# A change to a kernel

A Trainium2 kernel in raw Bass. Each change is traced through the code before it is run; then its result is given, and at the end why.

## The inputs

From the reference program:

~~~python
D_MODEL = 2048
BATCH = 1
SEQ = 256
DEPTH = 2
GLA_H = 4
GLA_DK = 64
GLA_DV = 128
GLA_GATE_RANK = 16
GLA_GATE_TAU = 16.0
GLA_CHUNK = 16
SSD_DINNER = 512
SSD_HD = 64
SSD_H = SSD_DINNER // SSD_HD
SSD_G = 2
SSD_N = 128
SSD_CONV = 4
SSD_CONV_DIM = SSD_DINNER + 2 * SSD_G * SSD_N
SSD_CHUNK = 64
MLA_H = 4
MLA_NOPE = 128
MLA_ROPE = 64
MLA_QK = MLA_NOPE + MLA_ROPE
MLA_V = 128
MLA_Q_LORA = 384
MLA_KV_LORA = 128
DIL_H = 4
DIL_HD = 128
DIL_CONFIGS = ((128, 1), (512, 4), (2048, 16))
DIL_MAX_W = 2048
Q_BLOCK = 128
ROPE_THETA = 10000.0
EPS = 1e-6
D_MIX = GLA_H * GLA_DV + SSD_DINNER + MLA_H * MLA_V + DIL_H * DIL_HD
IN_WIDTHS = (GLA_H * GLA_DV, SSD_DINNER, MLA_H * MLA_V, DIL_H * DIL_HD,
             GLA_H * GLA_DK, GLA_H * GLA_DK, GLA_H * GLA_DV, GLA_GATE_RANK,
             SSD_CONV_DIM, SSD_H,
             MLA_Q_LORA, MLA_KV_LORA, MLA_ROPE,
             DIL_H * DIL_HD, DIL_H * DIL_HD, DIL_H * DIL_HD)
N_IN = sum(IN_WIDTHS)
def setup_inputs(seed: int = 0) -> dict:
    key = jax.random.key(seed)
    ks = jax.random.split(key, 24)
    def nrm(k, shape, scale):
        return jax.random.normal(k, shape, jnp.float32) * scale
    def gain(k, n):
        return 1.0 + nrm(k, (DEPTH, n), 0.02)
    x = nrm(ks[0], (BATCH, SEQ, D_MODEL), 1.0)
    offs = jax.random.randint(ks[1], (BATCH, 1), 0, SEQ, dtype=jnp.int32)
    positions = offs + jnp.arange(SEQ, dtype=jnp.int32)[None, :]
    dt0 = jnp.exp(jax.random.uniform(ks[2], (DEPTH, SSD_H), jnp.float32, math.log(1e-3), math.log(1e-1)))
    return {
        'x': x,
        'positions': positions,
        'ln_g': gain(ks[3], D_MODEL),
        'w_in': nrm(ks[4], (DEPTH, D_MODEL, N_IN), D_MODEL ** -0.5),
        'w_out': nrm(ks[5], (DEPTH, D_MIX, D_MODEL), D_MIX ** -0.5),
        'gla_gate_w2': nrm(ks[6], (DEPTH, GLA_GATE_RANK, GLA_H * GLA_DK), GLA_GATE_RANK ** -0.5),
        'gla_gate_b': nrm(ks[7], (DEPTH, GLA_H * GLA_DK), 0.1),
        'gla_norm_g': gain(ks[8], GLA_DV),
        'ssd_conv_w': nrm(ks[9], (DEPTH, SSD_CONV, SSD_CONV_DIM), SSD_CONV ** -0.5),
        'ssd_conv_b': nrm(ks[10], (DEPTH, SSD_CONV_DIM), 0.02),
        'ssd_dt_bias': dt0 + jnp.log(-jnp.expm1(-dt0)),
        'ssd_A_log': jnp.log(jax.random.uniform(ks[11], (DEPTH, SSD_H), jnp.float32, 1.0, 16.0)),
        'ssd_D': 1.0 + nrm(ks[12], (DEPTH, SSD_H), 0.1),
        'ssd_norm_g': gain(ks[13], SSD_DINNER),
        'mla_q_norm_g': gain(ks[14], MLA_Q_LORA),
        'mla_kv_norm_g': gain(ks[15], MLA_KV_LORA),
        'mla_w_uq': nrm(ks[16], (DEPTH, MLA_Q_LORA, MLA_H * MLA_QK), MLA_Q_LORA ** -0.5),
        'mla_w_ukv': nrm(ks[17], (DEPTH, MLA_KV_LORA, MLA_H * (MLA_NOPE + MLA_V)), MLA_KV_LORA ** -0.5),
        'mla_q_head_g': gain(ks[18], MLA_QK),
        'mla_k_head_g': gain(ks[19], MLA_QK),
        'dil_q_g': gain(ks[20], DIL_HD),
        'dil_k_g': gain(ks[21], DIL_HD),
    }
def setup_inputs(seed=0):
    import zlib
    import numpy as np
    out = dict(_drawn_inputs(seed))
    spreads = {}
    factors = {'gla_gate_b': 3.525,
     'gla_norm_g': 7.82,
     'ssd_conv_b': 3.194,
     'ssd_norm_g': 4.186,
     'mla_q_norm_g': 8.0,
     'mla_kv_norm_g': 8.0,
     'mla_q_head_g': 8.0,
     'mla_k_head_g': 8.0,
     'dil_q_g': 8.0,
     'dil_k_g': 8.0}
    for name, (base, spread) in spreads.items():
        noise = np.random.default_rng([zlib.crc32(name.encode()), seed]).standard_normal(out[name].shape)
        drawn = base * np.exp(spread * noise) if base else spread * noise
        out[name] = jnp.asarray(drawn.astype(out[name].dtype))
    for name, factor in factors.items():
        out[name] = (out[name] * factor).astype(out[name].dtype)
    return out
~~~

## The kernel

This version passes the check below. Parts that the changes do not touch are left out, as marked.

~~~python
from contextlib import ExitStack
import numpy as np
import concourse.bass as bass
from concourse import mybir
ALU = mybir.AluOpType
ACT = mybir.ActivationFunctionType
AX = mybir.AxisListType
F32 = mybir.dt.float32
F32R = mybir.dt.float32r
U8 = mybir.dt.uint8
I32 = mybir.dt.int32
P = 128
S, D, DEPTH = 256, 2048, 2
# ... lines 14 to 31 left out
GA, GB, GC, GD = range(4)
# ... lines 33 to 45 left out
GATE_ORDER = (GB, GA, GC, GD)
GATE_BLOCK = {}
for _g in GATE_ORDER:
    GATE_BLOCK[len(BLOCKS)] = _g
    BLOCKS.append(("gate", _g * WB, WB))
N_INB = len(BLOCKS)
OUT_BLOCK = {}
for _c in range(D // WB):
    OUT_BLOCK[len(BLOCKS)] = _c
    BLOCKS.append(("out", _c * WB, WB))
UK = 2
UPB = KT // UK
UNITS = len(BLOCKS) * UPB
U_OUT = N_INB * UPB
UNIT_AT = [0]
for _, _, _w in BLOCKS:
    for _ in range(UPB):
        UNIT_AT.append(UNIT_AT[-1] + P * UK * _w)
PROJ = [("q", k, MLA_H * MLA_QK) for k in range(MLA_QL // P)] + [("kv", MLA_QL // P, MLA_H * (MLA_NOPE + MLA_V))]
for _, _, _w in PROJ:
    UNIT_AT.append(UNIT_AT[-1] + P * _w)
Q_AT, KV_AT = 68, 72
STREAM = []
for _n in range(UNITS):
    STREAM.append(_n)
    STREAM += [UNITS + j for j, (_which, _, _) in enumerate(PROJ) if _n == {"q": Q_AT, "kv": KV_AT}[_which]]
PLACE = {_n: _g for _g, _n in enumerate(STREAM)}
PER_LAYER = len(STREAM)
RAW, SPLIT = 4, 4
assert PER_LAYER % RAW == 0 and PER_LAYER % SPLIT == 0
PIECES = [[(0, 1), (1, 2)] + [(k, k + 2) for k in range(2, KT, 2)]] + [[(k, k + 4) for k in range(0, KT, 4)]] * (DEPTH - 1)
PIECE_BASE = [sum(map(len, PIECES[:l])) for l in range(DEPTH + 1)]
WARM = 2
GLA_AT = 26
XDT_AT = 72
TURN_AT = 35
LEVELS = (64, 32, 16, 8, 4, 2, 1)
NEG = -1e30
C_ID, C_TRI, C_ONE, C_TRI2 = 0, 128, 256, 384
C_CZ, C_CM = 512, 640
C_DA = 768
C_DM = 1024
C_FR = 1280
NC = C_FR + DIL_HD // 2
def tables():
    c = np.zeros((P, NC), np.float32)
    i = np.arange(P)
    c[:, C_ID:C_ID + P] = i[:, None] == i[None, :]
    c[:, C_TRI:C_TRI + P] = i[:, None] <= i[None, :]
    c[:, C_ONE:C_ONE + P] = 1
    c[:, C_TRI2:C_TRI2 + P] = i[:, None] <= i[None, :]
    c[:, C_CM:C_CM + P] = np.where(i[None, :] <= i[:, None], 0, NEG)
    far = (P + i[:, None]) - np.arange(2 * P)[None, :]
    taps = sum(((far >= 0) & (far <= w) & (far % d == 0)).astype(np.float32) for w, d in DIL_CONFIGS)
    c[:, C_DA:C_DA + 2 * P] = np.where(taps > 0, 0, NEG)
    c[:, C_DM:C_DM + 2 * P] = taps
    half = DIL_HD // 2
    powers = np.float32(-np.log(10000.0)) * np.arange(half, dtype=np.float32) * np.float32(2.0 / DIL_HD)
    c[:, C_FR:] = np.exp(powers.astype(np.float64))
    m = np.zeros((P, 1 + len(LEVELS), P), np.uint8)
    m[:, 0] = i[:, None] == i[None, :]
    for n, b in enumerate(LEVELS):
        key, query = i[:, None], i[None, :]
        m[:, 1 + n] = (key // (2 * b) == query // (2 * b)) & (key % (2 * b) < b) & (query % (2 * b) >= b)
    return c, m.reshape(P, -1)
def unit_order(w_in, w_out, w_uq, w_ukv):
    blocks = [
        (w_out if kind == "out" else w_in)[:, k0 * P:(k0 + UK) * P, c0:c0 + w]
        .reshape(DEPTH, UK, P, w).transpose(0, 2, 1, 3).reshape(DEPTH, -1)
        for kind, c0, w in BLOCKS for k0 in range(0, KT, UK)]
    return np.concatenate(blocks + [w_uq.reshape(DEPTH, -1), w_ukv.reshape(DEPTH, -1)], axis=1)
PARAM_WIDTHS = {"gla_ng": 128, "ssd_ng": 512, "q_ng": 384, "kv_ng": 128, "q_hg": 192, "k_hg": 192, "dq_g": 128, "dk_g": 128,
                "dtb": 8, "alog": 8}
PARAM_NAMES = ("gla_norm_g", "ssd_norm_g", "mla_q_norm_g", "mla_kv_norm_g", "mla_q_head_g", "mla_k_head_g", "dil_q_g", "dil_k_g",
               "ssd_dt_bias", "ssd_A_log")
def parameter_rows(inputs):
    rows = np.concatenate([inputs[n] for n in PARAM_NAMES], axis=1)
    return np.ascontiguousarray(np.repeat(rows[:, None, :], P, axis=1))
def columns(ln_g, conv_w, conv_b, D_skip):
    D_skip = np.repeat(D_skip, SSD_HD, axis=1)
    return np.ascontiguousarray(np.concatenate([a.reshape(-1, P) for a in (ln_g, conv_w, conv_b, D_skip)]).T)
PE_AT = {"gla lr": 19, "gla z": 21}
for _n in range(8):
# ... lines 129 to 136 stand in the diff
               "gla level 0": ("act", "gla cross"), "gla out": ("dve", "gla o"),
               "ssd cum": ("dve", "ssd row"), "ssd gcol": ("act", "ssd gcol"), "ssd CB": ("dve", "ssd CB"), "ssd Y": ("dve", "ssd yT"),
               "mla cT": ("dve", "mla cT"), "mla rT": ("act", "mla rT")}
LAST_READER |= {f"gla level {n}": ("dve", f"gla merge {n}") for n in range(1, 8)}
LAST_READER |= {f"mla {w} {t}": ("act", f"mla {w} {t}") for w in ("q", "kv") for t in range(2)}
for _m in ("mla", "dil"):
    for _i in range(2):
        LAST_READER |= {f"{_m} S {_i}": ("dve", f"{_m} max {_i}"), f"{_m} PT {_i}": ("act", f"{_m} PT {_i}"),
                        f"{_m} O {_i}": ("dve", f"{_m} O {_i}")}
LAST_READER |= {f"yT {_j}": ("dve", f"yT {_j}") for _j in range(4)}
JOBS = list(PE_AT)
Y_TURN = {1: 97, 0: 100, 2: 107}
Y_SPLIT = [110, 112, 114, 117]
X_NEXT = {UNITS - 21: 0, UNITS - 13: 1, UNITS - 5: 2}
EVAC_AT = {(b + 1) * UPB + 2: b for b in range(1, N_INB)} | {14: 0}
X_LOAD = [6, 7, 8, 9]
X_STATS = [12, 13]
CONSTS_LOAD = 10
ROWS_LOAD = [60, 61, 62, 63]
PARAMS_LOAD = [20, 4]
ORDER = {
    "pe":
        "gla lr, gla z, gla level 0, gla level 1, gla level 2, gla level 3, gla level 4, gla level 5, "
        "gla level 6, gla level 7, gla out, ssd cum, ssd gcol, ssd CB, "
        "mla cT, ssd Y, mla rT, "
        "mla S 0, mla PT 0, mla S 1, mla O 0, mla PT 1, mla O 1, dil S 0, dil PT 0, dil S 1, dil O 0, "
        "dil PT 1, dil O 1, yT 3",
    "act":
        "x rs sum, evac 0, evac 1, gla lr, gla abs, gla exp, gla ln, evac 2, gla E 0, gla E 1, "
        "gla E 2, gla cross, gla E 3, gla E 4, evac 3, gla E 5, gla E 6, gla E 7, evac 4, ssd abs, ssd exp, "
        "ssd eA, ssd ln, conv 3 1, gla rs sum, conv 3 0, evac 5, ssd silu 1, "
        "mla crs sum, ssd gcol, evac 6, ssd silu 0, ssd exp 0, evac 7, mla cT, ssd xD, ssd exp 1, mla q 0, mla q 1, mla rs 0 sum, "
        "evac 8, mla kv 0, mla kv 1, mla rs 1 sum, dil rs 0 sum, evac 9, dil rs 1 sum, mla qT, mla rT, evac 10, "
        "mla P 0, ssd rs sum, mla PT 0, mla P 1, evac 11, dil qT, mla PT 1, dil P 0, dil PT 0, "
        "evac 12, dil P 1, dil PT 1, yT 0, yT 1, yT 2, evac 13, yT 3",
    "dve":
        "pad, gla turn, gla dots, gla zero 0, gla zero 1, gla la, gla scan 0, gla scan 1, gla D 0, gla D 1, gla W 0, gla D 2, gla W 1, gla D 3, "
        "gla W 2, gla merge 1, gla D 4, gla W 3, gla merge 2, gla D 5, gla W 4, gla merge 3, gla D 6, gla W 5, "
        "gla merge 4, gla D 7, gla W 6, gla merge 5, gla W 7, gla merge 6, ssd turn, gla merge 7, ssd dt0, ssd dt, "
# ... lines 176 to 183 stand in the diff
        "x rs mean, x rs, gla rs mean, gla rs, mla crs mean, mla crs, mla rs 0 mean, mla rs 0, mla rs 1 mean, "
        "mla rs 1, dil rs 0 mean, dil rs 0, dil rs 1 mean, dil rs 1, ssd rs mean, ssd rs",
}
ORDER = {e: names.split(", ") for e, names in ORDER.items()}
def build(nc, xT_d, x_d, pos_d, cols_d, w_d, params_d, gla_w2, gla_b,
          consts_d, masks_d, out_d):
    ctx = ExitStack()
    with ctx:
        def sb(name, shape, dt=F32):
            return ctx.enter_context(nc.sbuf_tensor(name, shape, dt))
        def sem(name):
            return ctx.enter_context(nc.semaphore(name))
        x = sb("x", [P, T, D])
        raw = sb("raw", [P, RAW, UK * WB])
        w_hi = sb("w_hi", [P, SPLIT, UK * WB], F32R)
        w_lo = sb("w_lo", [P, SPLIT, UK * WB], F32R)
        a_hi = sb("a_hi", [P, KT, S], F32R)
        a_lo = sb("a_lo", [P, KT, S], F32R)
        u = sb("u", [P, T, N_U])
        o = sb("o", [P, 4, T, WB])
        cst = sb("cst", [P, NC])
        lmask = sb("lmask", [P, 1 + len(LEVELS), P], U8)
        angle = sb("angle", [P, 2 * T * DIL_HD // 2])
        sc = sb("sincos", [P, 2, T, DIL_HD // 2])
        allp = sb("allp", [P, ROWS])
        cum_row = sb("cum_row", [P, S])
        row_d = nc.dram_tensor("ssd_rows", (SSD_H, S), F32, kind="Internal").ap()
        posi = sb("posi", [P, T], I32)
        posf = sb("posf", [P, T])
        param, at = {}, 0
        param_rows = sb("param_rows", [P, sum(PARAM_WIDTHS.values())])
        for k, n in PARAM_WIDTHS.items():
            param[k] = param_rows[:, at:at + n]
            at += n
        cT_hi = sb("cT_hi", [P, len(PROJ), S], F32R)
        cT_lo = sb("cT_lo", [P, len(PROJ), S], F32R)
        w2 = sb("w2", [P, 256])
        powers = sb("powers", [P, 17])
        eps, minus_half, log_scale = powers[:, 0:8], powers[:, 8:16], powers[:, 16:17]
        fold = sb("fold", [P, S * 4])
        st = sb("st", [P, 161])
        sth = sb("sth", [P, 64])
        ar = sb("arena", [P, 7704])
        def gain(l, k):
            return allp[:, l * KT + k:l * KT + k + 1]
        def tap_weight(l, j, f):
            c = CONV_W + (l * SSD_TAPS + j) * SSD_CT + f
            return allp[:, c:c + 1]
        def skip(l, f):
            c = SKIP + l * (SSD_DI // P) + f
            return allp[:, c:c + 1]
        def conv_bias(l, f):
            c = CONV_B + l * SSD_CT + f
            return allp[:, c:c + 1]
        ident = cst[:, C_ID:C_ID + P]
        tri = cst[:, C_TRI:C_TRI + P]
        ones = cst[:, C_ONE:C_ONE + P]
        tri_ones = cst[:, C_TRI:C_TRI + 2 * P]
        def one_row(rows):
            return cst[0:rows, C_ONE:C_ONE + 1].to_broadcast([rows, S])
        cmask = cst[:, C_CZ:C_CZ + 2 * P]
        dadd = cst[:, C_DA:C_DA + 2 * P]
        dmul = cst[:, C_DM:C_DM + 2 * P]
        def A(start, size, pat=None, **k):
            v = ar[:, start:start + size]
            return v.rearrange(pat, **k) if pat else v
        def two(v, n):
            return v.rearrange("p (a b) -> p a b", a=n)
        xT0 = u[:, 0, 0:KT * S].rearrange("p (k s) -> p k s", k=KT)
        alrT = A(7192, S)
        qT = o[:, 2, 0, :].rearrange("p (a s) -> p a s", a=2)
        kT = o[:, 2, 1, :].rearrange("p (a s) -> p a s", a=2)
        acc = o[:, 3].rearrange("p r (t a q) -> p r t a q", t=T, a=2)
        GT = two(A(0, 512), 2)
        Dl = [A(512, 512), A(1024, 512)]
        Wl = [A(1536, 512), A(2048, 512)]
        Ql = [A(6168 + 512 * i, 512, "p (r t a s) -> p r t a s", r=2, t=T, a=2) for i in range(2)]
        cross = A(2560, 512, "p (r a q) -> p r a q", r=2, a=2)
        la = two(A(3072, 512), 2)
        lt = two(A(3584, 512), 2)
# ... lines 264 to 269 left out
        SQUARES = {}
        OUT, BACK = {"mla k": 3, "ssd y": 6}, {"mla k": 6, "dil k": 8, "ssd y": 9}
        SQUARES["mla q"] = fold[:, :], A(3072, 1024), 79
        SQUARES["mla k"] = A(6656, 1024), A(1024, 1024), 83
        SQUARES["dil q"] = fold[:, :], u[:, 0, 0:1024], 90
        SQUARES["dil k"] = u[:, 1, 0:1024], A(6656, 1024), 92
        SQUARES["ssd x"] = A(3072, 1024), A(3072, 1024), 62
        for _j, _n in Y_TURN.items():
            SQUARES[f"y {_j}"] = A(_j * 1024, 1024), A(_j * 1024, 1024), _n
        SQUARES["ssd y"] = A(4096, 1024), A(4096, 1024), 81
# ... lines 280 to 284 left out
        def y_columns(j):
            if j in Y_TURN:
                return SQUARES[f"y {j}"][1].rearrange("p (i c a) -> p i c a", i=4, a=32)
# ... lines 288 to 301 left out
        Pb, PT = two(A(4096, 768), 2), two(A(4864, 768), 2)
# ... lines 303 to 315 left out
        mx, nm, sm, ri = stat(124, 4), stat(128, 4), (stat(132, 4), stat(140, 4)), stat(136, 4)
# ... lines 317 to 327 left out
        squares_out_done, squares_in = ({name: sem(name.replace(" ", "_") + end) for name in SQUARES} for end in ("_squares_out", "_squares_in"))
        squares_d = {name: nc.dram_tensor(name.replace(" ", "_") + "_squares", (P, 4 * S), F32, kind="Internal").ap() for name in SQUARES}
# ... lines 330 to 366 left out
        def _(sp):
            def squares_out(l, name):
                sp.wait_ge(*reached("dve", l)(f"{name} squares"))
                sp.dma_start(squares_d[name], SQUARES[name][0]).then_inc(squares_out_done[name], 16)
            def squares_back(l, name):
                sp.wait_ge(squares_out_done[name], 16 * (l + 1))
                if name == "mla k":
                    sp.wait_ge(*reached("dve", l)("mla rope"))
                if name == "dil k":
                    sp.wait_ge(*reached("dve", l)("dil rope 1"))
                away, to = squares_d[name].rearrange("(i b) (f c) -> f b i c", b=32, f=4), SQUARES[name][1]
# ... lines 378 to 381 left out
            for l in range(DEPTH):
                for g, n in enumerate(STREAM):
# ... lines 384 to 399 left out
                    for name, (_, _, at) in SQUARES.items():
# ... lines 401 to 404 left out
                    if n == PARAMS_LOAD[l]:
                        if l:
                            sp.wait_ge(*reached("dve", l - 1)(f"y {GB}"))
# ... lines 408 to 474 left out
        def _(pe):
# ... lines 476 to 487 left out
            for l in range(DEPTH):
# ... lines 489 to 626 left out
                def ssd_Y():
# ... lines 628 to 637 left out
                    last.then_inc(*signal("pe", "ssd Y"))
# ... lines 639 to 647 left out
                def projection(g, j):
                    which, k, cols = PROJ[j]
                    first = which == "kv" or k == 0
# ... lines 651 to 655 left out
                    ends = which == "kv" or k == MLA_QL // P - 1
# ... lines 657 to 673 left out
                def scores(m, i, q, rope):
                    pe.wait_ge(*act("mla rT" if rope else "dil qT"))
# ... lines 676 to 678 left out
                    k = SQUARES[f"{m} k"][1].rearrange("p (i h t a) -> p h t i a", i=4, h=4, t=T)
                    for r in range(2):
                        for t, (c0, c1, qs) in enumerate(parts):
                            last = pe.matmul(ps[:, r, c0:c1], q[:, 2 * i + r, qs], k[:, 2 * i + r, 0:t + 1],
                                             start=c0 == 0, stop=not rope and c0 == P)
                    if rope:
# ... lines 685 to 689 left out
                def probs_T(m, i):
# ... lines 691 to 695 left out
                    last.then_inc(*signal("pe", f"{m} PT {i}"))
                def values(m, i, v):
                    pe.wait_ge(*act(f"{m} PT {i}"))
                    ps = bank()
                    for r in range(2):
                        h, c = 2 * i + r, slice(r * P, (r + 1) * P)
                        hv = slice(h * P, (h + 1) * P)
                        pe.matmul(ps[:, 0, c], PT[:, r, 0:P], v[:, 0, hv], start=True, stop=True)
                        pe.matmul(ps[:, 1, c], PT[:, r, P:2 * P], v[:, 0, hv], start=True, stop=False)
                        last = pe.matmul(ps[:, 1, c], PT[:, r, 2 * P:3 * P], v[:, 1, hv], start=False, stop=True)
                    last.then_inc(*signal("pe", f"{m} O {i}"))
                def mla_rT():
                    pe.wait_ge(*dve("mla rope"))
                    rr = mrr.rearrange("p t (a b) d -> p t a (b d)", b=2)
                    heads_T("mla rT", lambda t, h: rr[:, t, h])
                run = {"gla lr": gla_lr, "gla z": gla_z,
                       "gla out": gla_out, "ssd cum": ssd_cum, "ssd gcol": ssd_gcol, "ssd CB": ssd_CB, "ssd Y": ssd_Y, "mla cT": mla_cT,
                       "mla rT": mla_rT}
                def stages(n):
                    for name in PE_AT:
# ... lines 716 to 728 left out
                        elif name.startswith("mla PT"):
                            probs_T("mla", i)
                        elif name.startswith("dil PT"):
                            probs_T("dil", i)
                        elif name.startswith("mla O"):
                            values("mla", i, mv)
                        elif name.startswith("dil O"):
# ... lines 736 to 755 left out
        def _(act_):
# ... lines 757 to 774 left out
            for l in range(DEPTH):
# ... lines 776 to 805 left out
                def evac(b):
# ... lines 807 to 814 left out
                    else:
# ... lines 816 to 818 left out
                        act_.wait_ge(*(used(l, UNITS + len(PROJ) - 1) if g == 0 else dve(f"gated {GB}" if g == 1 else f"y {GATE_ORDER[g - 1]}")))
# ... lines 820 to 882 left out
                def ssd_sq():
                    act_.wait_ge(*dve(f"gated {GB}"))
                    for t in range(T):
                        for g in range(SSD_G):
                            c = slice(g * 256, (g + 1) * 256)
                            last = A_(bsq[:, t, c], o[:, GB, t, c], ACT.Square, scale=256 ** -0.5, accum_out=bss[:, 2 * t + g:2 * t + g + 1])
# ... lines 889 to 908 left out
                def mla_kv(t):
                    act_.wait_ge(*used(l, UNITS + len(PROJ) - 1))
                    ps = pair_of(f"mla kv {t}").rearrange("p b (h c) -> p (b h) c", h=2)
                    A_(mqk[:, t, 4:8, 0:P], ps[:, :, 0:P], ACT.Copy)
                    A_(mqk[:, t, 4:8, P:MLA_QK], u[:, t, COL["ckr"]:COL["ckr"] + 64].unsqueeze(1).to_broadcast([P, 4, 64]), ACT.Copy)
                    A_(mv[:, t, :].rearrange("p (h c) -> p h c", h=4), ps[:, :, P:2 * P], ACT.Copy).then_inc(*signal("act", f"mla kv {t}"))
                def head_sums(m, i):
                    if m == "mla":
                        act_.wait_ge(*me("mla kv 1" if i else "mla q 1"))
                        buf, sq, total = mqk, msq, mss
                    else:
                        act_.wait_ge(*me("dil rs 0 sum" if i else "mla rs 1 sum"))
                        act_.wait_ge(*pe("ssd Y"))
# ... lines 922 to 927 left out
                def heads_T(name, to):
                    act_.wait_ge(squares_in[name], 16 * 4 * (l + 1))
                    act_.wait_ge(*dve("mla rope" if name == "mla q" else "dil rope 1"))
                    A_(to.rearrange("p h (t i a) -> p i (h t) a", t=T, i=4), SQUARES[name][1].rearrange("p (i c a) -> p i c a", i=4, a=32), ACT.Copy).then_inc(*signal("act", name + "T"))
                def mla_rT():
                    act_.wait_ge(*pe("mla rT"))
                    A_(mrT.rearrange("p a b s -> p (a b) s"), pair_of("mla rT").rearrange("p b (k s) -> p (b k) s", k=2), ACT.Copy).then_inc(*signal("act", "mla rT"))
                def probs(m, i):
                    act_.wait_ge(*dve(f"{m} nmax {i}"))
# ... lines 937 to 942 left out
                def probs_T(m, i):
                    act_.wait_ge(*pe(f"{m} PT {i}"))
                    A_(PT[:, :, :], pair_of(f"{m} PT {i}")[:, :, 0:384], ACT.Copy).then_inc(*signal("act", f"{m} PT {i}"))
                for place, n in enumerate(STREAM):
# ... lines 947 to 962 left out
                    if n == slot("mla rT"):
# ... lines 964 to 1006 left out
                    for i in range(2):
                        if n == slot(f"mla q {i}", 3 + i):
                            mla_q(i)
                        if n == slot(f"mla kv {i}", 3 + i):
# ... lines 1011 to 1023 left out
                    for m in ("mla", "dil"):
                        for i in range(2):
                            if n == slot(f"{m} S {i}"):
                                probs(m, i)
                            if n == slot(f"{m} PT {i}"):
# ... lines 1029 to 1035 left out
        def _(v):
# ... lines 1037 to 1062 left out
            for l in range(DEPTH):
# ... lines 1064 to 1084 left out
                def gated(g):
                    b = [k for k in GATE_BLOCK if GATE_BLOCK[k] == g][0]
                    v.wait_ge(*act(f"evac {b}"))
                    if g == GB:
                        v.wait_ge(squares_in["ssd y"], 16 * 4 * (l + 1))
                        TT(by_f(o[:, GB].rearrange("p t c -> p (t c)")), SQUARES["ssd y"][1].rearrange("p (f c b) -> p f c b", f=4, b=32),
                           by_f(gate.rearrange("p t c -> p (t c)")), ALU.mult).then_inc(*sig(f"gated {g}"))
                        return
                    v.wait_ge(*me({GA: "gla o", GC: "mla O 1", GD: "dil O 1"}[g]))
                    TT(o[:, g], o[:, g], gate, ALU.mult).then_inc(*sig(f"y {g}"))
                def y_squares(j):
                    v.wait_ge(*me(f"y {j}"))
                    v.wait_ge(*pe("mla S 1"))
                    turn_squares(SQUARES[f"y {j}"][0], o[:, j].rearrange("p t (k c) -> p t k c", k=4)).then_inc(*sig(f"y {j} squares"))
# ... lines 1099 to 1213 left out
                def ssd_x_squares():
                    v.wait_ge(*act("ssd silu 0"))
                    feature_squares(SQUARES["ssd x"][0], conv).then_inc(*sig("ssd x squares"))
                def ssd_xdt():
                    v.wait_ge(squares_in["ssd x"], 16 * 4 * (l + 1))
                    to = xdt.rearrange("p t (k e f b) -> p e f (t k) b", k=4, e=2, f=2)
                    rows = SQUARES["ssd x"][1].rearrange("p (e f c b) -> p e f c b", e=2, f=2, b=32)
# ... lines 1221 to 1242 left out
                def ssd_add():
                    v.wait_ge(*pe("ssd Y"))
                    v.wait_ge(*act("ssd xD"))
                    TT(bsq, bsq, pair_of("ssd Y"), ALU.add).then_inc(*sig("ssd yT"))
                def ssd_y_squares():
                    v.wait_ge(*me("ssd yT"))
                    feature_squares(SQUARES["ssd y"][0], ssd_yT).then_inc(*sig("ssd y squares"))
                def ssd_norm():
                    v.wait_ge(*pool("ssd rs"))
                    for t in range(T):
                        for g in range(SSD_G):
                            c = slice(g * 256, (g + 1) * 256)
                            last = STT(o[:, GB, t, c], o[:, GB, t, c], brs[:, 2 * t + g:2 * t + g + 1], param["ssd_ng"][:, c], ALU.mult, ALU.mult)
                    last.then_inc(*sig(f"y {GB}"))
# ... lines 1257 to 1274 left out
                def head_squares(name):
                    m, i = name[:3], "qkr".index(name[4])
                    if name == "dil q":
                        v.wait_ge(squares_out_done["mla q"], 16 * (l + 1))
                    if name == "mla q" and l:
                        v.wait_ge(squares_out_done["dil q"], 16 * l)
                    v.wait_ge(*me(f"mla n {i} 1" if m == "mla" else f"dil rope {i}"))
                    heads = (mqk if m == "mla" else dqk)[:, :, 4 * i:4 * i + 4, 0:P]
                    turn_squares(SQUARES[name][0], heads).then_inc(*sig(f"{name} squares"))
                def rope_products(name, after, x1, x2, tmp, nh, hd, step):
                    v.wait_ge(setup["act"], 1)
                    if name == "dil rope 0":
# ... lines 1287 to 1292 left out
                    TT(tmp[3], x1, s, ALU.mult).then_inc(*sig(name + " products"))
                def rope_sums(name, y1, y2, tmp):
                    v.wait_ge(*me(name + " products"))
                    TT(y1, tmp[0], tmp[1], ALU.subtract)
                    TT(y2, tmp[2], tmp[3], ALU.add).then_inc(*sig(name))
                def smax(m, i):
                    v.wait_ge(*pe(f"{m} S {i}"))
                    if (m, i) == ("mla", 0):
                        v.wait_ge(*me(f"gated {GB}"))
                    if i:
                        v.wait_ge(*pe(f"{m} PT {i - 1}"))
# ... lines 1304 to 1313 left out
                    TS(nm, mx, -SC[m], None, ALU.mult).then_inc(*sig(f"{m} nmax {i}"))
# ... lines 1315 to 1322 left out
                def out_heads(m, i):
# ... lines 1324 to 1327 left out
                    if (m, i) != ("mla", 0):
                        v.wait_ge(*me(f"{m} O 0" if i else "mla O 1"))
                    v.reciprocal(ri, sm[i]).then_inc(*sig(f"{m} ri {i}"))
                    v.wait_ge(*me(f"{m} ri {i}"))
                    v.wait_ge(*pe(f"{m} O {i}"))
                    ps = pair_of(f"{m} O {i}")
                    g = GC if m == "mla" else GD
                    for t in range(T):
                        for r in range(2):
                            h, j = 2 * i + r, 2 * r + t
                            last = TS(o[:, g, t, h * P:(h + 1) * P], ps[:, t, r * P:(r + 1) * P], ri[:, j:j + 1], None, ALU.mult)
                    last.then_inc(*sig(f"{m} O {i}"))
                for place, n in enumerate(STREAM):
# ... lines 1341 to 1359 left out
                        x_update(OUT_BLOCK[b], b % 2, used(l, (b + 1) * UPB - 1))
                    if 14 < n < 19:
                        gla_turn(n - 15)
                    if n == 19:
                        v.wait_ge(setup["pool"], 3)
                        gla_dots()
                    if n == 20:
                        gla_diagonal()
                    for i in range(2):
                        if n == 21 + i:
                            v.memset(Wl[i], 0.0)
                            v.memset(Ql[i].rearrange("p r t a s -> p (r t a s)"), 0.0).then_inc(*sig(f"gla zero {i}"))
                    if n == slot("gla z", 4):
                        gla_la()
                        for p in range(2):
                            gla_scan(p)
                    if n == GLA_AT:
                        gla_D(0)
                        gla_D(1)
                        gla_W(0)
                    for i in range(1, 8):
                        if n == PE_AT[f"gla level {i - 1}"] + 1:
                            if i < 7:
                                gla_D(i + 1)
                            gla_W(i)
                        if n == PE_AT[f"gla level {i}"] + 3:
                            gla_merge(i)
                    if TURN_AT <= n < TURN_AT + 8:
                        ssd_turn(*divmod(n - TURN_AT, 4))
                    if n == 45:
                        ssd_dt0()
                    if n == 47:
                        ssd_la()
                    for i in range(2):
                        for s in range(6):
                            if n == (54, 48)[i] + s:
                                conv_step(i, s)
                    if n == slot("gla out", 4):
                        gla_norm()
                    if n == slot("ssd cum"):
                        ssd_row()
                    if n == slot("ssd CB"):
                        ssd_CB()
                    for t in range(T):
                        if n == 60 + t:
                            mla_cn(t)
                    for g in range(2):
                        for h in range(4):
                            if n == (62 + h, 69 + h // 2)[g]:
                                ssd_E(g, h)
                        if n == (71, 73)[g]:
                            ssd_M(g)
                    if n == SQUARES["ssd x"][2]:
                        ssd_x_squares()
                    if n == XDT_AT:
                        ssd_xdt()
                    if n == 67:
                        mla_cT()
                    if n == slot("ssd Y"):
                        ssd_add()
                    for t in range(T):
                        if n == 77 + t:
                            head_norm("mla", 0, t)
                        if n == 81 + t:
                            head_norm("mla", 1, t)
                    if n == SQUARES["ssd y"][2]:
                        ssd_y_squares()
                    for name in ("mla q", "mla k"):
                        if n == SQUARES[name][2]:
                            head_squares(name)
                    if n == 83:
                        rope_products("mla rope", "mla n 1 1", mqk[:, :, :, P:P + 32], mqk[:, :, :, P + 32:P + 64], mtmp, 8, 32, 2)
                    if n == 84:
                        rope_sums("mla rope", mrr[:, :, :, 0:32], mrr[:, :, :, 32:64], mtmp)
                    for i in range(2):
                        b = dqk[:, :, 4 * i:4 * i + 4]
                        if n == 86 + i:
                            for t in range(T):
                                head_norm("dil", i, t)
                        if n == 88 + 2 * i:
# ... lines 1440 to 1448 stand in the diff
                                smax(m, i)
                                if m == "dil":
                                    taps(i)
                            if n == slot(f"{m} O {i}"):
                                out_heads(m, i)
                    if l + 1 < DEPTH and n in X_NEXT:
# ... lines 1455 to 1462 stand in the diff
                        gated(GA)
                    for j in Y_TURN:
                        if n == Y_TURN[j] and j != GC:
                            y_squares(j)
                    if n == 107:
                        gated(GC)
                        y_squares(GC)
                    if n == 115:
                        gated(GD)
                    if l + 1 < DEPTH and n == UNITS - 3:
                        xT_lo(0, l + 1)
            c = D - WB
            v.wait_ge(last_tile, 1)
            v.tensor_tensor(x[:, 0, c:], x[:, 0, c:], acc_ps[:, 1, 0], ALU.add).then_inc(x_updated, 1)
            v.wait_ge(*used(DEPTH - 1, UNITS - 1))
            for i in range(2):
                h = slice(i * WB // 2, (i + 1) * WB // 2)
                part = x[:, 1, c + h.start:c + h.stop]
                v.tensor_tensor(part, part, acc_ps[:, 1, 1, h], ALU.add).then_inc(x_updated, 1)
_INS = ["positions", "gla_gate_w2", "gla_gate_b"]
_OUTS = [((1, S, D), "float32")]
def kernel(**inputs):
    import concourse.bacc as _bacc
    from concourse.bass_utils import run_bass_kernel_spmd as _run
    consts, masks = tables()
    inputs = {n: np.asarray(a) for n, a in inputs.items()}
    given = {"xT": np.ascontiguousarray(inputs["x"].reshape(S, KT, P).transpose(2, 1, 0)), "x": np.ascontiguousarray(inputs["x"])}
    given |= {n: np.ascontiguousarray(inputs[n]) for n in _INS[:1]}
    given |= {"cols": columns(inputs["ln_g"], inputs["ssd_conv_w"], inputs["ssd_conv_b"], inputs["ssd_D"]),
              "weights": unit_order(inputs["w_in"], inputs["w_out"], inputs["mla_w_uq"], inputs["mla_w_ukv"]), "params": parameter_rows(inputs)}
    given |= {n: np.ascontiguousarray(inputs[n]) for n in _INS[1:]} | {"consts": consts, "masks": masks}
    nc = _bacc.Bacc("TRN2", target_bir_lowering=False, num_devices=1)
    arrays, args = {}, []
    for name, a in given.items():
        arrays[f"in_{name}_dram"] = a
        args.append(nc.dram_tensor(f"in_{name}_dram", a.shape, mybir.dt.from_np(a.dtype), kind="ExternalInput").ap())
    for i, (shape, dtype) in enumerate(_OUTS):
        args.append(nc.dram_tensor(f"out_{i}_dram", shape, mybir.dt.from_np(np.dtype(dtype)), kind="ExternalOutput").ap())
    build(nc, *args)
    r = _run(nc, [arrays], core_ids=[0])
    return r.results[0]["out_0_dram"]
~~~

## The check

Each version is built for the chip and then run in the instruction-level simulator with its race detector on. The run must end, and the outputs must be finite and agree with the reference within bounds. A version can fail by a data race, a semaphore race, a deadlock, NaN or inf, wrong values, a read of memory that it has not written, or a refusal by the build. The simulator fills memory that was never written with NaN and refuses most reads of bytes that still belong to an earlier tile. The race detector takes semaphore waits and drains, with what follows from them, as order. Queue order serves between TensorE's matmuls and transposes, except in the row-tile case below; on another engine it does not order a compute instruction's write after an earlier compute instruction's read, whatever the distance. It also counts as data races, when nothing orders them, two engines on one PSUM bank and 32-partition quadrant, reads included; two matmuls from different row tiles of one tiling mode into one bank and quadrant; and two Pool instructions in which different Q7 cores both read or both write the same 16 partitions, the cores being counted from each operand's start partition. A wait on an engine's compute instruction covers its earlier compute instructions. Most reads of SBUF or PSUM bytes last written under another tensor's name are refused, padding included.

## Change 1, to the kernel above

~~~diff
--- before.py
+++ after.py
@@ -129,8 +129,8 @@
     PE_AT[f"gla level {_n}"] = 26 + 2 * _n
 PE_AT |= {"gla out": 45, "ssd cum": 50, "ssd gcol": 54, "ssd CB": 56,
           "mla cT": 64, "mla q 0": Q_AT, "mla q 1": Q_AT, "mla kv 0": KV_AT,
-          "mla kv 1": KV_AT, "ssd Y": 76, "mla rT": 87, "mla S 0": 89, "mla PT 0": 92,
-          "mla S 1": 93, "mla O 0": 94, "mla PT 1": 96, "mla O 1": 98, "dil S 0": 99,
+          "mla kv 1": KV_AT, "ssd Y": 76, "mla rT": 87, "mla S 0": 89, "mla PT 0": 93,
+          "mla S 1": 94, "mla O 0": 95, "mla PT 1": 97, "mla O 1": 98, "dil S 0": 99,
           "dil PT 0": 102, "dil S 1": 103, "dil O 0": 104, "dil PT 1": 106, "dil O 1": 108,
           "yT 3": 114}
 LAST_READER = {"gla lr": ("act", "gla lr"), "gla z": ("dve", "gla la"),
@@ -176,8 +176,8 @@
         "ssd la, conv 1 0, conv 1 1, gla o, conv 1 2, conv 1 3, conv 1 4, conv 1 5, ssd row, conv 0 0, conv 0 1, conv 0 2, "
         "conv 0 3, conv 0 4, conv 0 5, ssd CB, mla cn, ssd x squares, ssd E 0, mla cT, ssd E 1, ssd M 0, ssd xdt, ssd M 1, "
         "mla n 0 0, mla n 0 1, ssd yT, mla q squares, mla n 1 0, ssd y squares, mla n 1 1, mla k squares, mla rope products, mla rope, dil n 0 0, dil n 0 1, "
-        "dil n 1 0, dil n 1 1, dil rope 0 products, dil rope 0, dil rope 1 products, dil q squares, dil rope 1, gated 1, dil k squares, mla max 0, "
-        "mla nmax 0, mla max 1, mla nmax 1, y 1, mla ri 0, mla O 0, y 1 squares, y 0, y 0 squares, mla ri 1, mla O 1, dil max 0, "
+        "dil n 1 0, dil n 1 1, dil rope 0 products, dil rope 0, dil rope 1 products, dil q squares, dil rope 1, gated 1, mla max 0, "
+        "mla nmax 0, dil k squares, y 1, mla max 1, mla nmax 1, y 1 squares, mla ri 0, mla O 0, y 0, y 0 squares, mla ri 1, mla O 1, dil max 0, "
         "dil nmax 0, dil P 0, dil max 1, dil nmax 1, dil P 1, dil ri 0, dil O 0, y 2, y 2 squares, yT 0, dil ri 1, dil O 1, yT 1, "
         "yT 2, y 3, yT 3, x turn 0, x turn 1, x turn 2",
     "pool":
@@ -1440,9 +1440,10 @@
                             rope_products(f"dil rope {i}", "dil rope 0" if i else "dil n 1 1", b[:, :, :, 0:64], b[:, :, :, 64:128], dtmp, 4, 64, 1)
                         if n == 89 + 2 * i:
                             rope_sums(f"dil rope {i}", b[:, :, :, 0:64], b[:, :, :, 64:128], dtmp)
-                    for name in ("dil q", "dil k"):
-                        if n == SQUARES[name][2]:
-                            head_squares(name)
+                    if n == SQUARES["dil q"][2]:
+                        head_squares("dil q")
+                    if n == 91:
+                        gated(GB)
                     for m in ("mla", "dil"):
                         for i in range(2):
                             if n == slot(f"{m} S {i}"):
@@ -1455,8 +1456,8 @@
                         j = X_NEXT[n]
                         v.wait_ge(x_updated, updated(l, j))
                         turn(xturned[j], x[:, :, j * WB:(j + 1) * WB]).then_inc(*sig(f"x turn {j}"))
-                    if n == 91:
-                        gated(GB)
+                    if n == SQUARES["dil k"][2]:
+                        head_squares("dil k")
                     if n == 96:
                         ssd_norm()
                     if n == 99:
~~~

### Trace

1. The diff by hunk.
   - `PE_AT`: `mla PT 0` 92→93, `mla S 1` 93→94, `mla O 0` 94→95, `mla PT 1` 96→97. This moves the jobs' slots on PE, Activation and DVE; PSUM pairs, `Pb`, `PT`, `nm`, `sm` are involved.
   - DVE `ORDER`: `dil k squares` goes behind `mla nmax 0`; `y 1` goes before `mla max 1`; `y 1 squares` goes before `mla ri 0`.
   - DVE loop: `gated(GB)` at 91 moves before the score loop, and `dil q` squares stay there.
   - DVE loop: `dil k` squares at 92 move behind the score loop.

2. Does the hand-written DVE order equal the emitted one? The default offset of `slot` is left out, but the passing order fixes it. `dil k squares` (92, emitted before the score loop) and `gated 1` (91, after it) both preceded `mla max 0`, so 89+d ≥ 92. `mla max 1` preceded `y 1` at 96, so 93+d ≤ 96. Hence d = 3.
   - 90: rope 1 products, dil q squares. 91: rope 1, gated 1. 92: max 0, nmax 0, then dil k squares.
   - 96: `ssd_norm`, so `y 1`. 97: max 1, nmax 1, then y 1 squares. 98: ri 0, O 0. Then y 0, and 100: y 0 squares. 101: ri 1, O 1.
   The new string lists exactly this, so `reached` and `me` counts stay true.

3. Orders of PE and Activation were not edited. PE: 89, 93, 94, 95, 97, 98, 99 gives S 0, PT 0, S 1, O 0, PT 1, O 1, dil S 0, as listed. Activation: P 0 at 92, PT 0 at 96, P 1 at 97, evac 11 at (11+1)·8+2 = 98, PT 1 at 100, dil P 0 at 102. `ssd rs sum` lay between 92 and the old 95, and `dil qT` between evac 11 at 98 and the old PT 1 at 99. Their exact lines are left out; a later PT 0 or PT 1 does not cross either at those places. The list still matches.

4. Can the later slots deadlock against the four weight buffers? O 0 at PE 95 needs Activation PT 0 at 96. A split of unit 96 into slot 0 of `SPLIT = 4` needs PE done with 92, already true. PT 1 at PE 97 needs P 1 at Activation 97, which needs nmax 1 at DVE 97, which waits for PE `S 1` (94) and `PT 0` (93). Those are behind PE 97. O 1 at PE 98 needs PT 1 at Activation 100; unit 100 needs unit 96 used, which PE has passed. The largest reach is two units, inside four buffers.

5. Does the added order inside DVE close a circle? `y 1` now stands before `mla max 1` and waits for `pool("ssd rs")`. That comes from Activation `ssd rs sum`, behind `mla P 0`, which waits for `mla nmax 0`, and behind `gated 1`. Both precede `y 1` on DVE. `y 1 squares` waits for `pe("mla S 1")`: PE reaches it after PT 0, which needs only P 0 and its bank. No term needs `mla max 1` or `mla O 0`.

6. PSUM pairs. The allocator is left out, but `LAST_READER` and the job sequence are unchanged. If two pairs alternate, S 1 follows max 0 (DVE 92), O 0 follows the PT 0 copy (96), PT 1 follows max 1 (97), O 1 follows mla O 0 (DVE 98), and dil S 0 follows the PT 1 copy (100). Each reader sits behind only older PE work. O 0's reader moved behind `y 1 squares`, whose wait on S 1 is met before PE 98. A wider ring asks for older readers still.

7. `gated(GB)` reads `SQUARES["ssd y"][1]`, `A(4096, 1024)`, and `Pb` is `A(4096, 768)`. Could softmax now overwrite it early? `smax("mla", 0)` keeps `v.wait_ge(*me(f"gated {GB}"))`, and gated at 91 is emitted ahead of max 0 at 92, so this wait is on an earlier instruction. Its input also has `v.wait_ge(squares_in["ssd y"], 16 * 4 * (l + 1))`, and evac 10 is at 90. The overlap is closed.

8. Moving `dil k squares` removes cover: formerly a wait for `mla nmax 0` also covered the squares' reads of `dqk` and writes of `u[:, 1, 0:1024]`. Activation between P 0 and P 1 loses that: P 0, `ssd rs sum`, PT 0. P 1 waits nmax 1, which again follows the squares, so evac 11 and dil qT keep the cover. `ssd_sq` waited only for gated 1, which already stood before the squares, and PT 0 writes 4864–5632. Could `dqk` lie there or under `Pb`? Its definition is left out. It spans 2·8·128 = 2048 columns and is live at 86, while `A(4096, 1024)` receives ssd y near 90, 1024–2048 and 3072–4096 are the mla k and q destinations, and 6656–7680 is the mla k source and dil k destination. The arena has no free run of 2048 columns, so neither `Pb` nor `PT` touches it.

9. Does the later squares reach DRAM in time? The SP wait names `dil k squares` through `reached`, so its copy cannot leave early. The return waits for `squares_out_done`, and the reader is dil S 0 at PE 99. SP at return place 92+8 = 100 needs only older PE and DVE units: DVE 92 waits for PE S 0 at 89. Even SP places carrying the y 1 copy need DVE 97, whose waits end at PE 94. The source write still follows `me("dil rope 1")`.

10. Shared statistics: `mla nmax 1` writes `nm` after `pe("mla PT 0")`, which follows Activation P 0, the reader of `nm`. `sm` has one buffer per i, so `ri 0` behind max 1 reads an untouched `sm[0]`; `ri` for i = 1 still follows `me("mla O 0")`. `y 1 squares` writes `A(1024, 1024)`, the mla k operand of the scores, behind the S 1 wait. `y 0` squares hold the same wait.

11. The second layer repeats with counts shifted by one layer. `PARAMS_LOAD` waits for `y 1` of the previous layer by name, which still marks the last `ssd_ng` read. No operand, shape or tensor name is new.

12. The forecast is a pass. The riskiest new access is the `mla max 0` stage beginning on `Pb` right behind gated 1; the `me` wait on `gated 1` closes it. The remaining risk is an unseen writer that leaned on nmax 0 covering the dil k squares.

Verdict before the run: it passes the check (chance of passing: 86 in 100).

### Result

The version passed the check.

## Why change 1 passed

A near version deadlocked:

~~~text
DeadlockException: Deadlock detected!
simulate(): machine quiescent with 49 timeline(s) still parked — deadlock:
  core 0 I-2476: parked on SemWait { wait: SyncWait { sync_type: semaphore, id: 153, ant_name: Some("hi_done"), wait_mode: sem_ge_imm, wait_value: Some(98), wait_reg: None }, receive_overhead_ns: 29 }
  core 0 I-308: parked on SemWait { wait: SyncWait { sync_type: semaphore, id: 154, ant_name: Some("split_done"), wait_mode: sem_ge_imm, wait_value: Some(102), wait_reg: None }, receive_overhead_ns: 0 }
[cut]
~~~

From that version to this one:

~~~diff
--- before.py
+++ after.py
@@ -177,6 +177,6 @@
         "conv 0 3, conv 0 4, conv 0 5, ssd CB, mla cn, ssd x squares, ssd E 0, mla cT, ssd E 1, ssd M 0, ssd xdt, ssd M 1, "
         "mla n 0 0, mla n 0 1, ssd yT, mla q squares, mla n 1 0, ssd y squares, mla n 1 1, mla k squares, mla rope products, mla rope, dil n 0 0, dil n 0 1, "
-        "dil n 1 0, dil n 1 1, dil rope 0 products, dil rope 0, dil rope 1 products, dil q squares, dil rope 1, mla max 0, "
-        "mla nmax 0, gated 1, dil k squares, y 1, mla max 1, mla nmax 1, y 1 squares, mla ri 0, mla O 0, y 0, y 0 squares, mla ri 1, mla O 1, dil max 0, "
+        "dil n 1 0, dil n 1 1, dil rope 0 products, dil rope 0, dil rope 1 products, dil q squares, dil rope 1, gated 1, mla max 0, "
+        "mla nmax 0, dil k squares, y 1, mla max 1, mla nmax 1, y 1 squares, mla ri 0, mla O 0, y 0, y 0 squares, mla ri 1, mla O 1, dil max 0, "
         "dil nmax 0, dil P 0, dil max 1, dil nmax 1, dil P 1, dil ri 0, dil O 0, y 2, y 2 squares, yT 0, dil ri 1, dil O 1, yT 1, "
         "yT 2, y 3, yT 3, x turn 0, x turn 1, x turn 2",
@@ -1443,4 +1443,6 @@
                     if n == SQUARES["dil q"][2]:
                         head_squares("dil q")
+                    if n == 91:
+                        gated(GB)
                     for m in ("mla", "dil"):
                         for i in range(2):
@@ -1455,6 +1457,4 @@
                         v.wait_ge(x_updated, updated(l, j))
                         turn(xturned[j], x[:, :, j * WB:(j + 1) * WB]).then_inc(*sig(f"x turn {j}"))
-                    if n == 92:
-                        gated(GB)
                     if n == SQUARES["dil k"][2]:
                         head_squares("dil k")
~~~

The wait in `smax` is the place most easily broken. For `("mla", 0)` it holds `v.wait_ge(*me(f"gated {GB}"))`, because `gated(GB)` reads `A(4096, 1024)` and `Pb` is `A(4096, 768)`. This is DVE waiting on DVE, so `gated 1` must be issued first. Here `if n == 91: gated(GB)` stands ahead of the score loop, `mla max 0` comes at 92, and `ORDER` lists `gated 1, mla max 0`.

The near version had `if n == 92: gated(GB)` behind that loop and listed `mla nmax 0, gated 1`. DVE would then stop in `mla max 0`, waiting for a count that only its own later instruction raises. The message shows waits parked on `hi_done` (98) and `split_done` (102), but not the DVE wait. That these hang downstream of DVE is likely.

The deciding rule comes from the code: an in-order queue cannot wait for an instruction behind it.

The other moves hold too. `mla max 1` still waits for `mla PT 0`, `y 1 squares` for `mla S 1`, and the `ORDER` string matches the places emitted.

On a chip. No chip run of this version is shown, and a pass in the simulator leaves that open.

The trace in hindsight. The forecast was right. Step 7 decided it, with the emission order from step 2, whose slot offset 3 recounts correctly.

Step 8's "The arena has no free run of 2048 columns" does not hold at 92 taken alone: the `mla k` source has been copied out before `mla S 0`, and `dil k` returns only after its squares, so at 92 the listed ranges leave 5120 to 7704, 2584 columns, overlapping `PT` up to 5632; the step needs `dqk` to be live at 86 too. Where `dqk` lies is left out; the result settles that doubt for the checker.

Steps 3, 4, 6 and 9 lean on left-out lines: the Activation places, the buffer waits, the pair allocator and the SP places. The pass settles their outcome, not their mechanism.

To carry over. When jobs move within one engine's unrolled schedule, find each wait that engine makes on its own signals and check that the awaited job is still emitted earlier, including statement order inside the loop body.
